# A change to a kernel

A Trainium2 kernel in raw Bass. Each change is traced through the code before it is run; then its result is given, and at the end why.

## The inputs

From the reference program:

~~~python
D_MODEL = 1024
BATCH = 1
SEQ = 1024
DEPTH = 2
DEC_BATCH = 8
DEC_SEQ = 4
PAST_LEN = 256
PAGE_SIZE = 128
N_MIXERS = 2
N_CONV_LAYERS = (DEPTH + 1) // 2
N_ATTN_LAYERS = DEPTH // 2
N_HEADS = 16
HEAD_DIM = D_MODEL // N_HEADS
CONV_WIDTH = 3
D_FF = 2816
Q_BLOCK = 128
NORM_EPS = 1e-6
SB_BIAS_MEAN = -6.0
kernel_name = "hybrid_shortconv_stickbreaking_convffn_step"
_drawn_inputs = setup_inputs
def setup_inputs(seed: int = 0) -> dict:
    key = jax.random.key(seed)
    ks = jax.random.split(key, 24)
    n_pages = PAST_LEN // PAGE_SIZE
    n_used = DEC_BATCH * n_pages
    n_pool = (5 * n_used + 3) // 4
    nrm = jax.random.normal
    f32 = jnp.float32
    d, w = D_MODEL, CONV_WIDTH
    perm = jax.random.permutation(ks[0], n_pool)[:n_used]
    page_table = perm.reshape(DEC_BATCH, n_pages).astype(jnp.int32)
    return {
        "x_prompt": nrm(ks[1], (BATCH, SEQ, d), f32),
        "x_sample": nrm(ks[2], (DEC_BATCH, DEC_SEQ, d), f32),
        "cache_k": nrm(ks[3], (N_ATTN_LAYERS, n_pool, PAGE_SIZE, N_HEADS, HEAD_DIM), f32),
        "cache_v": nrm(ks[4], (N_ATTN_LAYERS, n_pool, PAGE_SIZE, N_HEADS, HEAD_DIM), f32),
        "state_conv": nrm(ks[5], (N_CONV_LAYERS, DEC_BATCH, w - 1, d), f32),
        "state_ffn": nrm(ks[6], (DEPTH, DEC_BATCH, w - 1, D_FF), f32),
        "page_table": page_table,
        "norm_mix": 1.0 + 0.02 * nrm(ks[7], (DEPTH, d), f32),
        "norm_ffn": 1.0 + 0.02 * nrm(ks[8], (DEPTH, d), f32),
        "norm_final": 1.0 + 0.02 * nrm(ks[9], (d,), f32),
        "w_sc_in": nrm(ks[10], (N_CONV_LAYERS, d, 3 * d), f32) * d ** -0.5,
        "w_sc_dw": nrm(ks[11], (N_CONV_LAYERS, w, d), f32) * w ** -0.5,
        "w_sc_out": nrm(ks[12], (N_CONV_LAYERS, d, d), f32) * d ** -0.5,
        "w_qkv": nrm(ks[13], (N_ATTN_LAYERS, d, 3 * d), f32) * d ** -0.5,
        "w_o": nrm(ks[14], (N_ATTN_LAYERS, d, d), f32) * d ** -0.5,
        "sb_bias": SB_BIAS_MEAN + 0.5 * nrm(ks[19], (N_ATTN_LAYERS, N_HEADS), f32),
        "w_ffn_up": nrm(ks[15], (DEPTH, d, 2 * D_FF), f32) * d ** -0.5,
        "w_ffn_dw": nrm(ks[16], (DEPTH, w, D_FF), f32) * w ** -0.5,
        "b_ffn_dw": 0.01 * nrm(ks[17], (DEPTH, D_FF), f32),
        "w_ffn_down": nrm(ks[18], (DEPTH, D_FF, d), f32) * D_FF ** -0.5,
    }
def setup_inputs(seed=0):
    import zlib
    import numpy as np
    out = dict(_drawn_inputs(seed))
    spreads = {}
    factors = {'norm_final': 8.123,
     'sb_bias': 29.728,
     'b_ffn_dw': 8.0,
     'cache_k': 8.0,
     'cache_v': 8.0,
     'w_o': 8.0}
    for name, (base, spread) in spreads.items():
        noise = np.random.default_rng([zlib.crc32(name.encode()), seed]).standard_normal(out[name].shape)
        drawn = base * np.exp(spread * noise) if base else spread * noise
        out[name] = __import__('jax').numpy.asarray(drawn.astype(out[name].dtype))
    for name, factor in factors.items():
        out[name] = (out[name] * factor).astype(out[name].dtype)
    return out
~~~

## The kernel

This version passes the check below. Parts that the changes do not touch are left out, as marked.

~~~python
import concourse.bass as bass
from concourse import mybir
from contextlib import ExitStack
P = 128
D = 1024
KC = D // P
SEQ = 1024
NB, NT = 8, 4
NS = NB * NT
T = SEQ + NS
TJ = 3
TW = T // TJ
F = 2816
FC = F // P
CW = 3
H, DH = 16, 64
PAGES, PG = 2, 128
PAST = PAGES * PG
EPS = 1e-6
MASKED = -1e30
N_SC_IN, N_SC_OUT, N_FFN, N_QKV, N_WO = 3 * KC, KC, 3 * FC, 3 * KC, KC
T_SC_IN = 0
T_SC_OUT = T_SC_IN + N_SC_IN
T_FFN0 = T_SC_OUT + N_SC_OUT
T_QKV = T_FFN0 + N_FFN
T_WO = T_QKV + N_QKV
T_FFN1 = T_WO + N_WO
N_TILES = T_FFN1 + N_FFN
RAW, SPLIT = 2, 3
UNROLL = RAW * SPLIT
PAIRS = FC // 2
FFN_TRIPS = (PAIRS - 1) // 2
FFN_OUT = 4 * PAIRS + KC * PAIRS
TRIP_FILLS = 4 + KC
FULL = {}
FREE = {}
def _count():
    full, free = [0, 0], [0, 0]
    def phase(name, full0, full1, free0=None, free1=None):
        FULL[name] = tuple(full)
        FREE[name] = tuple(free)
        full[0] += full0
        full[1] += full1
        free[0] += full0 if free0 is None else free0
        free[1] += full1 if free1 is None else free1
# ... lines 46 to 57 left out
M_SC, M_FFN = 0, (KC, KC + FC)
H_SC_IN, H_SC_OUT, H_FFN0, H_QKV, H_WO, H_FFN1 = (KC * n for n in range(6))
QT = SEQ // P
TILE_ORDER = [QT - 1 - n for n in range(QT)]
STEPS = [(i, h) for i in TILE_ORDER for h in range(2)]
UNITS = [(j, first, min(4, i + 1 - first)) for j, (i, h) in enumerate(STEPS) for first in range(0, i + 1, 4)]
BY_ACT = [STEPS[j][0] >= 4 and first == 0 for j, first, n in UNITS]
N_STEPS, N_UNITS = len(STEPS), len(UNITS)
W_T = 4
AHEAD = W_T - 1
Y_BY_DVE = 5
def copied(u):
    return BY_ACT[u], sum(a == BY_ACT[u] for a in BY_ACT[:u + 1])
def first_unit(j):
    return min(u for u in range(N_UNITS) if UNITS[u][0] == j)
def turned_by(j):
    return 1 + max(u for u in range(N_UNITS) if UNITS[u][0] == j)
def build(nc, x_in, weights, taps_sc, taps_ffn, state_sc, state_ffn, gains, bias_heads, bias_rows,
# ... lines 76 to 78 left out
    ACT, ALU = mybir.ActivationFunctionType, mybir.AluOpType
    ds = bass.ds
    ctx = ExitStack()
    with ctx:
# ... lines 83 to 85 left out
        ctx.enter_context(nc.sbuf_tensor("arena", [P, arena // 4], f32))
        top = [base]
        def at(offset, name, shape, dt):
            return nc.alloc_sbuf_tensor_at(name, shape, dt, offset=offset)
        def size(shape, dt):
            n = 1
            for d in shape[1:]:
                n *= d
            return -(-n * (2 if dt == bf16 else 4) // 32) * 32
        def sb(name, shape, dt=f32):
            t = at(top[0], name, shape, dt)
            top[0] += size(shape, dt)
            assert top[0] <= base + arena, name
            return t
        x = sb("x", [P, KC, T])
        h_at = top[0]
        h_hi = sb("h_hi", [P, KC, T], f32r)
        h_lo = sb("h_lo", [P, KC, T], f32r)
        h_end = top[0]
        raw = [sb(f"raw{n}", [P, D]) for n in range(RAW)]
        w_hi = [sb(f"w_hi{n}", [P, D], f32r) for n in range(SPLIT)]
        w_lo = [sb(f"w_lo{n}", [P, D], f32r) for n in range(SPLIT)]
        mean = sb("mean", [P, P])
        ident = sb("ident", [P, P])
        ident_b = sb("ident_b", [P, P], bf16)
        diag_b = sb("diag_b", [P, P], bf16)
        new_b = sb("new_b", [P, NB // 2, NS], bf16)
        gain = sb("gain", [P, 5, KC])
        tap_sc = sb("tap_sc", [P, KC, CW + 1])
        tap_ffn = sb("tap_ffn", [P, 2 * FC, CW + 1])
        st_sc = sb("st_sc", [P, KC, NB, CW - 1])
        st_ffn = sb("st_ffn", [P, 2 * FC, NB, CW - 1])
        new_sc = sb("new_sc", [P, KC, (1 + NB) * (CW - 1)])
        bias_h = sb("bias_h", [P, 2, H])
# ... lines 120 to 136 left out
        top[0] = overlay
        a_hi = sb("a_hi", [P, 2, 2, T], f32r)
        a_lo = sb("a_lo", [P, 2, 2, T], f32r)
        assert top[0] == after_mixed
        q_t = sb("q_t", [P, T])
        k_t = sb("k_t", [P, T])
        v_t = sb("v_t", [P, T])
        v_rows = sb("v_rows", [P, QT, P])
        q_s = sb("q_s", [P, KC, NS])
        k_s = sb("k_s", [P, KC, NS])
        v_s = sb("v_s", [P, KC, NS])
        after_s = top[0]
        beta = [sb(f"beta{n}", [P, SEQ]) for n in range(2)]
        keep = [sb(f"keep{n}", [P, SEQ]) for n in range(2)]
        prod = sb("prod", [P, SEQ])
        w_t = [sb(f"w_t{n}", [P, 4, P]) for n in range(W_T)]
        top[0] = h_at
        page_k = [sb(f"page_k{n}", [P, KC, PAGES, PG]) for n in range(4)]
        page_v = [sb(f"page_v{n}", [P, PAGES, D]) for n in range(4)]
        assert top[0] <= h_end
        top[0] = after_mixed
        q_rows = [sb(f"q_rows{n}", [P, KC * (P + 2 * NT)]) for n in range(2)]
        assert top[0] <= after_s - 3 * size(q_s.shape, f32)
        top[0] = after_s
        v_new = sb("v_new", [NS, D])
        o_rows = sb("o_rows", [P, D])
        beta_s = [sb(f"beta_s{n}", [P, PAST + NS]) for n in range(2)]
        keep_s = [sb(f"keep_s{n}", [P, PAST + NS]) for n in range(2)]
# ... lines 165 to 167 left out
        bank = [ctx.enter_context(nc.psum_tensor(f"bank{n}", [P, 3 if n < 2 else 2, 512], f32)) for n in range(3)]
        out = [bank[0], bank[1]]
        spare = bank[2]
        def result(s):
            return out[s][:, :, 0:TW]
# ... lines 173 to 175 left out
        def sem(name):
            return ctx.enter_context(nc.semaphore(name))
        raw_loaded = [sem(f"raw_loaded{n}") for n in range(RAW)]
        w_high = sem("w_high")
        w_split = sem("w_split")
        w_used = sem("w_used")
        full = [sem("full0"), sem("full1")]
        taken = [sem("taken0"), sem("taken1")]
# ... lines 184 to 212 left out
        a_ready = sem("a_ready")
# ... lines 214 to 244 left out
        def _(sp):
            def load_tile(n, slot):
                sp.wait_ge(w_split, n + 1)
                sp.dma_start(raw[slot][:, :], weights[ds(n, 1), :, :].rearrange("o p n -> p (o n)")).then_inc(raw_loaded[slot], 16)
            sp.sem_inc(w_split, RAW)
            sp.sem_inc(s_scored, 2)
            sp.sem_inc(s_full, 2)
            load_tile(0, 0)
            for f in range(1, KC, 2):
                sp.dma_start(x[:, f, :], x_in[f, :, :]).then_inc(x_loaded[f], 16)
            load_tile(1, 1)
            sp.dma_start(tap_sc[:, :, :], taps_sc).then_inc(consts, 16)
            sp.dma_start(st_sc[:, :, :, :], state_sc).then_inc(state_loaded, 16)
            sp.dma_start(page_row[:, :], pages).then_inc(page_ids, 16)
            sp.dma_start(tap_ffn[:, :, :], taps_ffn).then_inc(consts, 16)
            sp.dma_start(ident[:, :], ident_in).then_inc(consts, 16)
            sp.dma_start(ident_b[:, :], ident_b_in).then_inc(consts, 16)
            sp.dma_start(diag_b[:, :], mask_diag).then_inc(consts, 16)
            for n in range(2, UNROLL):
                load_tile(n, n % RAW)
            sp.dma_start(new_b[:, :, :], mask_new).then_inc(consts, 16)
            sp.dma_start(bias_h[:, 0, :], bias_heads).then_inc(consts, 16)
            sp.dma_start(bias_r[:, 0:1], bias_rows).then_inc(consts, 16)
            sp.dma_start(st_ffn[:, :, :, :], state_ffn).then_inc(state_loaded, 16)
            early = T_WO + SPLIT + 1
            assert early % UNROLL == 0
            with sp.Fori(1, early // UNROLL) as i:
                for u in range(UNROLL):
                    load_tile(i * UNROLL + u, u % RAW)
            sp.wait_ge(page_ids, 16)
            sp.wait_ge(taken[0], FREE["qkv"][0] + 3 * (KC - 1) + 2 + 1)
            with sp.Fori(0, 2) as i:
                for pair in range(2):
                    def page(n, g):
                        return sp.value_load(page_row[0:1, ds(i * 8 + n * PAGES + g, 1)],
                                             min_val=0, max_val=cache_k.shape[0] - 1)
                    ids = [page(n, g) for n in (2 * pair, 2 * pair + 1) for g in range(PAGES)]
                    sp.wait_ge(s_scored, i * 2 + (pair + 1))
                    for n in (2 * pair, 2 * pair + 1):
                        for g in range(PAGES):
                            sp.dma_start(page_k[n][:, :, g, :],
                                         cache_k[ds(ids[n % 2 * PAGES + g], 1), :, :, :].rearrange("o p c t -> p (o c) t")).then_inc(page_k_in[n], 16)
                    sp.wait_ge(s_full, i * 2 + (pair + 1))
                    for n in (2 * pair, 2 * pair + 1):
                        for g in range(PAGES):
                            sp.dma_start(page_v[n][:, g, :],
                                         cache_v[ds(ids[n % 2 * PAGES + g], 1), :, :].rearrange("o p n -> p (o n)")).then_inc(page_v_in[n], 16)
            rest = N_TILES - early
            with sp.Fori(0, rest // UNROLL) as i:
                for u in range(UNROLL):
                    load_tile(i * UNROLL + (early + u), u % RAW)
            for n in range(rest - rest % UNROLL, rest):
                load_tile(early + n, n % RAW)
        @block.gpsimd
        def _(pool):
            def split_tile(n, slot, ring, nth):
                pool.wait_ge(raw_loaded[slot], nth * 16)
                pool.wait_ge(w_used, n + 1)
                pool.sem_inc(split_begun, 1)
                nc.gpsimd.tensor_copy(w_hi[ring][:, :], raw[slot][:, :]).then_inc(w_high, 1)
                pool.wait_ge(w_high, n + 1)
                nc.gpsimd.tensor_tensor(w_lo[ring][:, :], raw[slot][:, :], w_hi[ring][:, :].bitcast(f32),
                                        ALU.subtract).then_inc(w_split, 1)
            pool.sem_inc(w_used, SPLIT - 1)
            with pool.Fori(0, N_TILES // UNROLL) as i:
                for u in range(UNROLL):
                    split_tile(i * UNROLL + u, u % RAW, u % SPLIT, i * (UNROLL // RAW) + (u // RAW + 1))
            for n in range(N_TILES - N_TILES % UNROLL, N_TILES):
                split_tile(n, n % RAW, n % SPLIT, n // RAW + 1)
            for j in range(TJ):
                block = slice(j * TW, (j + 1) * TW)
                pool.wait_ge(rstd_made, 4 + j + 1)
                for f in range(Y_BY_DVE, KC):
                    if j == 0:
                        pool.wait_ge(y_gained, f + 1)
                    nc.gpsimd.tensor_tensor(y_rows[:, f, block], y_rows[:, f, block], rstd[:, block],
                                            ALU.mult).then_inc(y_by_pool, 1)
        @block.tensor
        def _(pe):
            def three(o, w, c0, hi, lo, first, last, counts=False):
                mm = nc.tensor.matmul(o, w_hi[w][:, c0:c0 + P], hi, start=first, stop=False)
                if counts:
                    mm.then_inc(w_used, 1)
                nc.tensor.matmul(o, w_hi[w][:, c0:c0 + P], lo, start=False, stop=False)
                return nc.tensor.matmul(o, w_lo[w][:, c0:c0 + P], hi, start=False, stop=last)
            def norm_sum(name, nth):
                pe.wait_ge(summed, KC * (nth + 1))
                pe.wait_ge(taken[0], FREE[name][0] + 1)
                for j in range(TJ):
                    mm = nc.tensor.matmul(out[0][:, j, 0:TW], mean[:, :], total[:, j * TW:(j + 1) * TW],
                                          start=True, stop=True)
                mm.then_inc(full[0], 1)
            def linear(tile, ring, s, fill, h_base=None, midway=None):
                pe.wait_ge(w_split, tile + (RAW + 1))
                pe.wait_ge(taken[s], fill + 1)
                for k in range(KC):
                    if h_base is not None:
                        pe.wait_ge(h_ready, h_base + k + 1)
                    for j in range(TJ):
                        mm = three(out[s][:, j, 0:TW], ring, k * P, h_hi[:, k, j * TW:(j + 1) * TW],
                                   h_lo[:, k, j * TW:(j + 1) * TW], k == 0, k == KC - 1,
                                   k == j == 0)
                    if k == 2 and midway is not None:
                        midway()
                mm.then_inc(full[s], 1)
            def tiles_of(name, tile0, h_base):
                for k in range(KC):
                    s = (k + 1) % 2
                    linear(tile0 + k, (tile0 + k) % SPLIT, s, FREE[name][s] + k // 2,
                           h_base if k == 0 else None)
            def up(tile, ring0, k0, name, trip, h_base=None, norm=None):
                for n in range(4):
                    s = (k0 + n + 1) % 2
                    linear(tile + n, (ring0 + n) % SPLIT, s, trip * TRIP_FILLS + (FREE[name][s] + (k0 + n) // 2),
                           h_base if n == 0 else None)
                    if n == 0 and norm is not None:
                        norm_sum(f"norm{norm}", norm)
            def down(tile, ring0, k0, name, trip, slot, group, early_release):
                order = [(f, kk) for f in range(KC) for kk in range(2)]
                if early_release:
                    order[-4:] = [(KC - 2, 0), (KC - 1, 0), (KC - 2, 1), (KC - 1, 1)]
                release = (KC - 2, 1) if early_release else (KC - 1, 1)
                for f, kk in order:
                    s = (k0 + f + 1) % 2
                    if f == 0:
                        pe.wait_ge(w_split, tile + (RAW + 1 + kk))
                        pe.wait_ge(a_ready, group * 2 + (3 + kk))
                    if kk == 0:
                        pe.wait_ge(taken[s], trip * TRIP_FILLS + (FREE[name][s] + (k0 + f) // 2 + 1))
                    for j in range(TJ):
                        mm = three(out[s][:, j, 0:TW], (ring0 + kk) % SPLIT, f * P,
                                   a_hi[:, slot, kk, j * TW:(j + 1) * TW],
                                   a_lo[:, slot, kk, j * TW:(j + 1) * TW], kk == 0, kk == 1,
                                   j == 0 and (f, kk) in (order[0], release))
                    if kk == 1:
                        mm.then_inc(full[s], 1)
            def ffn(layer):
                name = f"ffn{layer}"
                t0 = (T_FFN0, T_FFN1)[layer]
                g0 = layer * PAIRS
                up(t0, t0, 0, name, 0, (H_FFN0, H_FFN1)[layer], (1, 3)[layer])
                with pe.Fori(0, FFN_TRIPS) as i:
                    for n in range(2):
                        r0 = t0 + 4 + 6 * n
                        k0 = 4 + (4 + KC) * n
                        up(i * 12 + r0, r0, k0, name, i)
                        down(i * 12 + (r0 + 4), r0 + 4, k0 + 4, name, i, n, i * 2 + (g0 + n), n == 1)
                last = 4 + 6 * (PAIRS - 1)
                down(t0 + last, t0 + last, 4 + (4 + KC) * (PAIRS - 1), name, 0, 0, g0 + PAIRS - 1, False)
            pe.wait_ge(made, 1)
            def sc_in(trip, first):
                for n in range(6):
                    s = (n + 1) % 2
                    linear(trip * 6 + n, n % SPLIT, s, trip * 3 + (FREE["sc_in"][s] + n // 2),
                           H_SC_IN if first and n == 0 else None)
                    if first and n == 0:
                        norm_sum("norm0", 0)
            sc_in(0, True)
            with pe.Fori(1, KC // 2) as i:
                sc_in(i, False)
            tiles_of("sc_out", T_SC_OUT, H_SC_OUT)
            ffn(0)
            def scores(pair, j):
                i, h = STEPS[j]
                rows = slice(DH * h, DH * h + DH)
                pe.wait_ge(keep_done, pair * N_STEPS + (j + 1))
                width = P * (i + 1)
                for n0 in range(0, width, 512):
                    n1 = min(n0 + 512, width)
                    nc.tensor.matmul(score[j % 2][:, n0:n1], q_t[rows, i * P:(i + 1) * P], k_t[rows, n0:n1],
                                     start=True, stop=n1 < width)
                nc.tensor.matmul(score[j % 2][:, width - P:width], ident_b[:, :], diag_b[:, :],
                                 start=False, stop=True).then_inc(scored, 1)
            def unit_copied(pair, u):
                by_act, n = copied(u)
                if by_act:
                    pe.wait_ge(w_t_by_act, pair * sum(BY_ACT) + n)
                else:
                    pe.wait_ge(w_t_by_dve, pair * (N_UNITS - sum(BY_ACT)) + n)
            def turn(pair, u):
                j, first, n = UNITS[u]
                pe.wait_ge(weighed, pair * N_STEPS + (j + 2))
                if u >= 2:
                    unit_copied(pair, u - 2)
                for b in range(n):
                    mm = nc.tensor.transpose(turned[u % 2][:, b * P:(b + 1) * P],
                                             beta[j % 2][:, (first + b) * P:(first + b + 1) * P], ident[:, :])
                mm.then_inc(turn_done, 1)
            def values(pair, u):
                j, first, n = UNITS[u]
                i, h = STEPS[j]
                unit_copied(pair, u)
                for b in range(n):
                    mm = nc.tensor.matmul(attended[DH * h:DH * h + DH, i * P:(i + 1) * P],
                                          v_rows[:, first + b, DH * h:DH * h + DH], w_t[u % W_T][:, b, :],
                                          start=first + b == 0, stop=first + b == i)
                mm.then_inc(pv_done, 1)
            norm_sum("norm2", 2)
            with pe.Fori(0, KC) as c:
                tile = c * 3 + T_QKV
                f0 = c * 3 + FREE["qkv"][0]
                f1 = c * 2 + FREE["qkv"][1]
                def first_scores():
                    pe.wait_ge(taken[0], f0 + 2)
                    pe.wait_ge(taken[1], f1 + 2)
                    scores(c, 0)
                    scores(c, 1)
                pe.wait_ge(taken[1], f1 + 1)
                linear(tile, T_QKV % SPLIT, 0, f0, H_QKV)
                linear(tile + 1, (T_QKV + 1) % SPLIT, 1, f1)
                linear(tile + 2, (T_QKV + 2) % SPLIT, 0, f0 + 1, None, first_scores)
                for u in range(-AHEAD, N_UNITS):
                    ahead = u + AHEAD
                    if ahead < N_UNITS:
                        j, first, _ = UNITS[ahead]
                        if first == 0 and j + 2 < N_STEPS:
                            scores(c, j + 2)
                        turn(c, ahead)
                    if u == -AHEAD:
                        pe.wait_ge(taken[0], f0 + 3)
                        for b in range(QT):
                            mm = nc.tensor.transpose(attended[:, b * P:(b + 1) * P],
                                                     v_t[:, b * P:(b + 1) * P], ident[:, :])
                        mm.then_inc(v_turned, 1)
                    if u == 0:
                        pe.wait_ge(v_ready, c + 1)
                    if u >= 0:
                        values(c, u)
            pe.wait_ge(taken[0], FREE["wo"][0] + 1)
            pe.wait_ge(taken[1], FREE["wo"][1] + 1)
            for c in range(KC):
                mm = nc.tensor.transpose(score[1][0:NS, c * P:(c + 1) * P], v_s[:, c, :], ident[:, :])
            mm.then_inc(s_vturned, 1)
            def sample_scores(bp):
                pe.wait_ge(s_set, bp + 1)
                bank_s = out[1][:, bp % 2, :]
                for b in range(2):
                    slot, rows = 2 * (bp % 2) + b, slice(64 * b, 64 * b + 64)
                    pe.wait_ge(page_k_in[slot], (bp // 2 + 1) * 32)
                    for c in range(KC):
                        nc.tensor.matmul(bank_s[rows, 0:PAST], q_rows[bp % 2][:, c * P + 64 * b:c * P + 64 * b + 64],
# ... lines 486 to 492 left out
            def sample_turn(bp):
                pe.wait_ge(s_weighed, bp + 1)
                w = beta_s[bp % 2]
                for g in range(PAGES):
                    nc.tensor.transpose(out[1][:, 2, g * P:(g + 1) * P], w[:, g * P:(g + 1) * P], ident[:, :])
                nc.tensor.transpose(out[1][0:NS, 2, PAST:PAST + P], w[:, PAST:PAST + NS],
                                    ident[:, :]).then_inc(s_turned, 1)
            def sample_values(bp):
# ... lines 501 to 506 left out
                for b in range(2):
                    slot, rows = 2 * (bp % 2) + b, slice(64 * b, 64 * b + 64)
                    pe.wait_ge(page_v_in[slot], (bp // 2 + 1) * 32)
                    for half in range(2):
                        for g in range(PAGES):
                            mm = nc.tensor.matmul(out[0][rows, half, :], w_ts[:, g, rows],
                                                  page_v[slot][:, g, 512 * half:512 * half + 512], start=False,
                                                  stop=g == PAGES - 1, skip_group_check=True)
                mm.then_inc(s_full, 1)
            def sample_out(bp):
                pe.wait_ge(s_o_rows, bp + 1)
                pe.wait_ge(s_out, bp + 1)
                for c in range(KC):
                    mm = nc.tensor.transpose(score[1][:, c * P:(c + 1) * P], o_rows[:, c * P:(c + 1) * P], ident[:, :])
                mm.then_inc(s_o_turned, 1)
            sample_scores(0)
            pe.wait_ge(s_vnew, 1)
# ... lines 524 to 536 left out
        def _(act):
            def act_op(o, i, func=ACT.Copy, **kw):
                return nc.scalar.activation(o, i, func, **kw)
# ... lines 540 to 542 left out
            act.sem_inc(convolved, 2)
            def norm(nth, layer_before, k_before, h_first):
                act.preload_act_table(ACT.Sqrt)
                def ready(f):
                    if nth == 0:
                        act.wait_ge(x_loaded[f], 16)
                    else:
                        k = k_before + f
                        s = (k + 1) % 2
                        act.wait_ge(taken[s], FREE[layer_before][s] + k // 2 + 2)
                def high(f):
                    act_op(h_hi[:, f, :], x[:, f, :], scale=gain[:, nth, f:f + 1]).then_inc(h_high, 1)
                def gained(f):
                    act_op(y_rows[:, f, :], x[:, f, :], scale=gain[:, nth, f:f + 1]).then_inc(y_gained, 1)
                def root():
                    act.wait_ge(full[0], FULL[f"norm{nth}"][0] + 1)
                    act_op(total[:, :].rearrange("p (a b) -> p a b", a=TJ), result(0), ACT.Sqrt,
                           bias=eps[:, 0:1]).then_inc(taken[0], 1)
                def square_of(f):
                    if f >= 2:
                        act.wait_ge(summed, KC * nth + f - 1)
                    act_op(square[f % 2][:, :], x[:, f, :], ACT.Square).then_inc(squared, 1)
                for f in range(KC):
                    if nth in (1, 3) and f == KC - 1:
                        s = (k_before + f + 1) % 2
                        act.wait_ge(full[s], FULL[layer_before][s] + (k_before + f) // 2 + 1)
                        for g in range(KC - 1):
                            high(g)
# ... lines 571 to 592 left out
                if nth == 4:
                    act.wait_ge(full[0], FULL["norm4"][0] + 1)
                    for j in range(TJ):
                        act_op(total[:, j * TW:(j + 1) * TW], out[0][:, j, 0:TW], ACT.Sqrt,
                               bias=eps[:, 0:1]).then_inc(root_made, 1)
                elif nth != 2:
                    root()
            def split_mixed(before_last=None):
                for f in range(KC):
                    if f == KC - 1 and before_last is not None:
                        before_last()
                    act_op(h_hi[:, f, :], mixed[:, f, :]).then_inc(h_high, 1)
            def samples(m, par, states, kept):
                tokens = ext[par][:, CW - 1 + SEQ:CW - 1 + T].rearrange("p (b t) -> p b t", t=NT)
                act_op(smp[par][:, :, CW - 1:], tokens).then_inc(smp_full, 1)
                act_op(smp[par][:, :, 0:CW - 1], states).then_inc(smp_full, 1)
                act_op(kept[:, 0:CW - 1], ext[par][:, SEQ:SEQ + CW - 1]).then_inc(smp_full, 1)
                act_op(kept[:, CW - 1:].rearrange("p (b t) -> p b t", t=CW - 1),
                       tokens[:, :, NT - CW + 1:]).then_inc(smp_full, 1)
            def ffn_chunk(m, par, chunk, layer, k, trip, slot, group):
                name = f"ffn{layer}"
                s = (k + 1) % 2
                act.wait_ge(taken[s], trip * TRIP_FILLS + (FREE[name][s] + k // 2 + 2))
                samples(m, par, st_ffn[:, ds(chunk + layer * FC, 1), :, :].rearrange("p o b t -> p (o b) t"),
                        new_ffn[:, ds(chunk, 1), :].rearrange("p o t -> p (o t)"))
# ... lines 618 to 622 left out
                s = (k + 2) % 2
                act.wait_ge(taken[s], trip * TRIP_FILLS + (FREE[name][s] + (k + 1) // 2 + 2))
                if par == 0 and group is not None:
                    act.wait_ge(taken[0], group)
                act_op(a_hi[:, slot, par, :], y[par][:, :]).then_inc(a_high, 1)
            def ffn(layer):
                name = f"ffn{layer}"
                m0 = M_FFN[layer]
                for p in range(2):
                    ffn_chunk(m0 + p, p, p, layer, 2 * p, 0, 0, None)
                with act.Fori(0, FFN_TRIPS) as i:
                    for n in range(2):
                        k0 = (4 + KC) * n + 4
                        for p in range(2):
                            ffn_chunk(i * 4 + (m0 + 2 + 2 * n + p), p, i * 4 + (2 + 2 * n + p), layer,
                                      k0 + 2 * p, i, (n + 1) % 2, i * TRIP_FILLS + (FREE[name][0] + (k0 - 1) // 2 + 2))
                act.wait_ge(smp_full, 4 * (m0 + FC))
                act.dma_start(ffn_out[layer], new_ffn[:, :, :]).then_inc(stored, 16)
            act.wait_ge(gain_loaded, 16)
            act.wait_ge(made, 2)
# ... lines 643 to 647 left out
            with act.Fori(0, KC // 2) as i:
                for n in range(2):
# ... lines 650 to 652 left out
                    act.wait_ge(convolved, m + 1)
                    act.wait_ge(full[s], i * 3 + (FULL["sc_in"][s] + k // 2 + 1))
                    act_op(c_gate[n][:, :].rearrange("p (a b) -> p a b", a=TJ), result(s)).then_inc(taken[s], 1)
                    s = (k + 2) % 2
                    act.wait_ge(taken[s], i * 3 + (FREE["sc_in"][s] + (k + 1) // 2 + 2))
                    samples(m, n, st_sc[:, ds(m, 1), :, :].rearrange("p o b t -> p (o b) t"),
                            new_sc[:, ds(m, 1), :].rearrange("p o t -> p (o t)"))
            act.wait_ge(smp_full, 4 * KC)
            act.dma_start(conv_out, new_sc[:, :, :]).then_inc(stored, 16)
            act.wait_ge(full[0], FULL["sc_out"][0])
            act.wait_ge(taken[1], FREE["sc_out"][1] + 1)
            split_mixed(lambda: act.wait_ge(taken[0], FREE["sc_out"][0] + 1))
            norm(1, "sc_out", 0, False)
            act.preload_act_table(ACT.Silu)
# ... lines 667 to 671 left out
            with act.Fori(0, KC) as c:
                def new_tokens(dst, src):
                    act_op(dst[:, ds(c, 1), :].rearrange("p o t -> p (o t)"), src[:, SEQ:T]).then_inc(new_copied, 1)
                def sigmoids(j):
                    i, h = STEPS[j]
                    width = P * (i + 1)
                    act.wait_ge(scored, c * N_STEPS + (j + 1))
                    if j >= 2:
                        act.wait_ge(turn_done, c * N_UNITS + turned_by(j - 2))
                    act_op(beta[j % 2][:, 0:width], score[j % 2][:, 0:width], ACT.Sigmoid,
                           bias=bias_pair[:, 0, h:h + 1]).then_inc(beta_done, 1)
                    act.wait_ge(scanned, c * N_STEPS + (j + 1))
                    act_op(keep[j % 2][:, 0:width], score[j % 2][:, 0:width], ACT.Sigmoid, scale=-1.0,
                           bias=bias_pair[:, 1, h:h + 1]).then_inc(keep_done, 1)
                def copy_turned(u):
                    act.wait_ge(turn_done, c * N_UNITS + (u + 1))
                    if u >= W_T:
                        act.wait_ge(pv_done, c * N_UNITS + (u - W_T + 1))
                    n = UNITS[u][2]
                    act_op(w_t[u % W_T][:, 0:n, :].rearrange("p a b -> p (a b)"),
                           turned[u % 2][:, 0:n * P]).then_inc(w_t_by_act, 1)
                act.wait_ge(taken[0], c * 3 + (FREE["qkv"][0] + 2))
                act_op(bias_pair[:, :, :], bias_h[:, :, ds(c * 2, 2)]).then_inc(pair_bias_set, 1)
                new_tokens(q_s, q_t)
# ... lines 696 to 718 left out
            def sample_sigmoids(bp):
                act.wait_ge(s_scored, bp + 3)
                z = out[1][:, bp % 2, 0:PAST + NS]
                act_op(beta_s[bp % 2][:, :], z, ACT.Sigmoid, bias=bias_r[:, 0:1]).then_inc(s_beta, 1)
                act_op(keep_s[bp % 2][:, :], z, ACT.Sigmoid, scale=-1.0, bias=bias_r[:, 1:2]).then_inc(s_keep, 1)
            def sample_rows(bp):
                act.wait_ge(s_full, bp + 3)
                act_op(o_rows[:, :], attended).then_inc(s_o_rows, 1)
# ... lines 727 to 745 left out
        def _(dve):
            V = nc.vector
# ... lines 748 to 759 left out
            def wide(t):
                return t.rearrange("p (a b) -> p a b", a=TJ)
            def norm(nth, add, h_first):
                def low(f):
                    dve.wait_ge(h_high, H_BASE[nth] + f + 1)
                    V.scalar_tensor_tensor(h_lo[:, f, :], x[:, f, :], gain[:, nth, f:f + 1],
                                           h_hi[:, f, :].bitcast(f32), ALU.mult, ALU.subtract).then_inc(h_ready, 1)
                def sum_up(f):
                    n = KC * nth + f
                    dve.wait_ge(squared, n + 1)
                    if f == 0:
                        V.tensor_copy(total[:, :], square[0][:, :]).then_inc(summed, 1)
                    else:
                        dve.wait_ge(summed, n)
                        V.tensor_tensor(total[:, :], total[:, :], square[f % 2][:, :], ALU.add).then_inc(summed, 1)
# ... lines 775 to 800 left out
            H_BASE = {0: H_SC_IN, 1: H_FFN0, 2: H_QKV, 3: H_FFN1}
            def split_mixed(h_base):
                for f in range(KC):
                    dve.wait_ge(h_high, h_base + f + 1)
                    V.tensor_tensor(h_lo[:, f, :], mixed[:, f, :], h_hi[:, f, :].bitcast(f32),
                                    ALU.subtract).then_inc(h_ready, 1)
# ... lines 807 to 843 left out
            def add_x(f, name, k, trip):
                s = (k + 1) % 2
                dve.wait_ge(full[s], trip * TRIP_FILLS + (FULL[name][s] + k // 2 + 1))
                xx = x[:, f, :].rearrange("p (a b) -> p a b", a=TJ)
                V.tensor_tensor(xx, xx, result(s), ALU.add).then_inc(taken[s], 1)
            def ffn(layer):
                name = f"ffn{layer}"
                m0 = M_FFN[layer]
                def up(m, chunk, k0, trip, slot):
                    for p in range(2):
                        ffn_chunk(m + p, p, chunk + p, layer, k0 + 2 * p, trip, slot)
                def down(k0, trip):
                    for f in range(KC):
                        add_x(f, name, k0 + f, trip)
                up(m0, 0, 0, 0, 0)
                with dve.Fori(0, FFN_TRIPS) as i:
                    for n in range(2):
                        k0 = (4 + KC) * n + 4
                        up(i * 4 + (m0 + 2 + 2 * n), i * 4 + (2 + 2 * n), k0, i, (n + 1) % 2)
                        down(k0 + 4, i)
                return lambda f: add_x(f, name, FFN_OUT - KC + f, 0)
# ... lines 865 to 900 left out
                def take(dst, s, full_nth, scale=None):
                    dve.wait_ge(full[s], full_nth + 1)
                    if scale is None:
                        V.tensor_tensor(wide(dst[:, :]), result(s), wide(rstd[:, :]), ALU.mult).then_inc(taken[s], 1)
                    else:
                        V.scalar_tensor_tensor(wide(dst[:, :]), result(s), scale, wide(rstd[:, :]),
                                               ALU.mult, ALU.mult).then_inc(taken[s], 1)
                def copy_turned(u):
                    dve.wait_ge(turn_done, c * N_UNITS + (u + 1))
                    if u >= W_T:
                        dve.wait_ge(pv_done, c * N_UNITS + (u - W_T + 1))
                    n = UNITS[u][2]
                    V.tensor_copy(w_t[u % W_T][:, 0:n, :].rearrange("p a b -> p (a b)"),
                                  turned[u % 2][:, 0:n * P]).then_inc(w_t_by_dve, 1)
                def weigh(j):
                    i = STEPS[j][0]
                    width = P * (i + 1)
                    dve.wait_ge(beta_done, c * N_STEPS + (j + 1))
                    dve.wait_ge(keep_done, c * N_STEPS + (j + 3))
                    dve.wait_ge(weighed, c * N_STEPS + (j + 1))
                    back = keep[j % 2][:, width - 1:0:-1]
                    V.tensor_tensor_scan(prod[:, width - 1:0:-1], back, back, 1.0,
                                         ALU.mult, ALU.bypass).then_inc(scanned, 1)
                    dve.wait_ge(scanned, c * N_STEPS + (j + 3))
                    V.tensor_tensor(beta[j % 2][:, 0:width - 1], beta[j % 2][:, 0:width - 1], prod[:, 1:width],
                                    ALU.mult).then_inc(weighed, 1)
# ... lines 927 to 945 left out
            def sample_q(bp):
                if bp >= 2:
                    dve.wait_ge(s_scored, bp + 1)
                for h in range(2):
                    rows = slice(DH * h, DH * h + DH)
                    o = q_rows[bp % 2][rows, :].rearrange("p (c r) -> p c r", c=KC)[:, :, 0:P]
                    o = o.rearrange("p c (b r) -> p c b r", b=2)[:, :, :, h * NT:(h + 1) * NT]
                    q = q_s[rows, :, bp * 2 * NT:(bp + 1) * 2 * NT].rearrange("p c (b t) -> p c b t", b=2)
                    last = V.tensor_copy(o, q)
                last.then_inc(s_set, 1)
            def sample_weigh(bp):
                dve.wait_ge(s_beta, bp + 1)
                dve.wait_ge(s_keep, bp + 1)
                if bp:
                    dve.wait_ge(s_weighed, bp)
                n, w, back = PAST + NS, beta_s[bp % 2], keep_s[bp % 2][:, PAST + NS - 1:0:-1]
                V.tensor_tensor_scan(prod_s[:, n - 1:0:-1], back, back, 1.0, ALU.mult, ALU.bypass).then_inc(s_scan, 1)
                dve.wait_ge(s_scan, bp + 1)
                V.tensor_tensor(w[:, 0:n - 1], w[:, 0:n - 1], prod_s[:, 1:n], ALU.mult).then_inc(s_weighed, 1)
            def sample_copy(bp):
                dve.wait_ge(s_turned, bp + 1)
                V.tensor_copy(w_ts[:, 0:PAGES, :].rearrange("p a b -> p (a b)"), out[1][:, 2, 0:PAST])
                V.tensor_copy(w_ts[0:NS, PAGES, :], out[1][0:NS, 2, PAST:PAST + P]).then_inc(s_wt, 1)
            def sample_take(bp):
                dve.wait_ge(s_o_turned, bp + 1)
                for h in range(2):
                    rows = slice(DH * h, DH * h + DH)
                    o = mixed[rows, :, SEQ + bp * 2 * NT:SEQ + (bp + 1) * 2 * NT].rearrange("p c (b t) -> p c b t", b=2)
                    r = score[1][rows, :].rearrange("p (c b r) -> p c b r", c=KC, b=2)
                    for c in range(KC):
                        last = V.tensor_copy(o[:, c, :, :], r[:, c, :, 8 * c + 4 * h:8 * c + 4 * h + NT])
                last.then_inc(s_out, 1)
# ... lines 978 to 1007 left out
def kernel(**inputs):
# ... lines 1009 to 1013 left out
    def by_features(v):
        v = v.reshape(v.shape[:-1] + (v.shape[-1] // P, P))
        return np.moveaxis(np.moveaxis(v, -1, 0), -1, 1)
    def tiles(w, order):
        k, n = w.shape
        t = w.reshape(k // P, P, n // P, P).transpose(2, 1, 0, 3).reshape(n // P, P, k)
        return t[order]
    tokens = np.concatenate([a["x_prompt"].reshape(SEQ, D), a["x_sample"].reshape(NS, D)])
    chunks = np.arange(KC)
    sc_in = tiles(a["w_sc_in"][0], np.stack([KC + chunks, 2 * KC + chunks, chunks], 1).ravel())
    qkv = tiles(a["w_qkv"][0], np.stack([chunks, KC + chunks, 2 * KC + chunks], 1).ravel())
    def ffn(layer):
        hidden = np.arange(FC)
        up = tiles(a["w_ffn_up"][layer], np.stack([hidden, FC + hidden], 1).ravel())
        down = a["w_ffn_down"][layer].reshape(FC, P, D)
        rows = [up[0:4]]
        for g in range(1, PAIRS):
            rows += [up[4 * g:4 * g + 4], down[2 * g - 2:2 * g]]
        return rows + [down[FC - 2:]]
# ... lines 1033 to 1045 left out
    arrays = {
# ... lines 1047 to 1054 left out
        "bias_rows": np.tile(np.repeat(a["sb_bias"].reshape(H), NT), 2).reshape(P, 1),
# ... lines 1056 to 1067 left out
    args = {k: nc.dram_tensor(k, v.shape, mybir.dt.from_np(v.dtype), kind="ExternalInput").ap()
            for k, v in arrays.items()}
    args |= {k: nc.dram_tensor(k, shape, mybir.dt.float32, kind="ExternalOutput").ap() for k, shape in outs.items()}
    build(nc, **args)
    got = run_bass_kernel_spmd(nc, [arrays], core_ids=[0]).results[0]
    def by_tokens(v):
        v = v.reshape(D, T).T
        return v[:SEQ], v[SEQ:]
# ... lines 1076 to 1078 left out
    def states(v):
        v = v.transpose(2, 1, 0).reshape((1 + NB) * (CW - 1), -1)
        return v[:CW - 1], v[CW - 1:].reshape(NB, CW - 1, -1)
# ... lines 1082 to 1089 left out
~~~

## The check

Each version is built for the chip and then run in the instruction-level simulator with its race detector on. The run must end, and the outputs must be finite and agree with the reference within bounds. A version can fail by a data race, a semaphore race, a deadlock, NaN or inf, wrong values, a read of memory that it has not written, or a refusal by the build. The simulator fills memory that was never written with NaN and refuses most reads of bytes that still belong to an earlier tile.

## Change 1, to the kernel above

~~~diff
--- before.py
+++ after.py
@@ -26,8 +26,31 @@
 T_WO = T_QKV + N_QKV
 T_FFN1 = T_WO + N_WO
 N_TILES = T_FFN1 + N_FFN
-RAW, SPLIT = 2, 3
-UNROLL = RAW * SPLIT
+RAW, RING = 2, 3
+SLOTS = 4
+UNROLL = RAW * RING
+GROUP = 6
+def ffn_place(n):
+    for layer, t0 in enumerate((T_FFN0, T_FFN1)):
+        if t0 <= n < t0 + N_FFN:
+            return layer, n - t0
+    return None, n
+def slot_of(n):
+    layer, m = ffn_place(n)
+    if layer is None:
+        return (n - T_QKV + 2 if n >= T_QKV else n) % RING
+    r = (m - 4) % GROUP if 4 <= m < N_FFN - 2 else m % 4 % 2
+    up, down = ((0, 1), (2, 3)) if layer == 0 else ((1, 2), (0, 3))
+    return up[r % 2] if r < 4 else down[r - 4]
+def free_at(n):
+    layer, m = ffn_place(n)
+    if layer is None:
+        return n if n == T_QKV + 1 else n - 1
+    if m < 6:
+        return n
+    if m >= N_FFN - 2:
+        return n - 1
+    return (n - 2, n - 1, n, n, n - 3, n - 4)[(m - 4) % GROUP]
 PAIRS = FC // 2
 FFN_TRIPS = (PAIRS - 1) // 2
 FFN_OUT = 4 * PAIRS + KC * PAIRS
@@ -103,8 +126,11 @@
         h_lo = sb("h_lo", [P, KC, T], f32r)
         h_end = top[0]
         raw = [sb(f"raw{n}", [P, D]) for n in range(RAW)]
-        w_hi = [sb(f"w_hi{n}", [P, D], f32r) for n in range(SPLIT)]
-        w_lo = [sb(f"w_lo{n}", [P, D], f32r) for n in range(SPLIT)]
+        w_hi, w_lo = [], []
+        for n in range(SLOTS):
+            spare_slot = top[0]
+            w_hi.append(sb(f"w_hi{n}", [P, D], f32r))
+            w_lo.append(sb(f"w_lo{n}", [P, D], f32r))
         mean = sb("mean", [P, P])
         ident = sb("ident", [P, P])
         ident_b = sb("ident_b", [P, P], bf16)
@@ -149,6 +175,7 @@
         beta = [sb(f"beta{n}", [P, SEQ]) for n in range(2)]
         keep = [sb(f"keep{n}", [P, SEQ]) for n in range(2)]
         prod = sb("prod", [P, SEQ])
+        top[0] = spare_slot
         w_t = [sb(f"w_t{n}", [P, 4, P]) for n in range(W_T)]
         top[0] = h_at
         page_k = [sb(f"page_k{n}", [P, KC, PAGES, PG]) for n in range(4)]
@@ -266,7 +293,7 @@
             sp.dma_start(bias_h[:, 0, :], bias_heads).then_inc(consts, 16)
             sp.dma_start(bias_r[:, 0:1], bias_rows).then_inc(consts, 16)
             sp.dma_start(st_ffn[:, :, :, :], state_ffn).then_inc(state_loaded, 16)
-            early = T_WO + SPLIT + 1
+            early = T_WO + RING + 1
             assert early % UNROLL == 0
             with sp.Fori(1, early // UNROLL) as i:
                 for u in range(UNROLL):
@@ -297,20 +324,33 @@
                 load_tile(early + n, n % RAW)
         @block.gpsimd
         def _(pool):
-            def split_tile(n, slot, ring, nth):
-                pool.wait_ge(raw_loaded[slot], nth * 16)
-                pool.wait_ge(w_used, n + 1)
+            def split_tile(n, like, i=0, stride=0):
+                raw_n, w = like % RAW, slot_of(like)
+                pool.wait_ge(raw_loaded[raw_n], i * (16 * stride // RAW) + (like // RAW + 1) * 16)
+                pool.wait_ge(w_used, i * stride + (free_at(like) + RING - 1))
                 pool.sem_inc(split_begun, 1)
-                nc.gpsimd.tensor_copy(w_hi[ring][:, :], raw[slot][:, :]).then_inc(w_high, 1)
+                nc.gpsimd.tensor_copy(w_hi[w][:, :], raw[raw_n][:, :]).then_inc(w_high, 1)
                 pool.wait_ge(w_high, n + 1)
-                nc.gpsimd.tensor_tensor(w_lo[ring][:, :], raw[slot][:, :], w_hi[ring][:, :].bitcast(f32),
+                nc.gpsimd.tensor_tensor(w_lo[w][:, :], raw[raw_n][:, :], w_hi[w][:, :].bitcast(f32),
                                         ALU.subtract).then_inc(w_split, 1)
-            pool.sem_inc(w_used, SPLIT - 1)
-            with pool.Fori(0, N_TILES // UNROLL) as i:
-                for u in range(UNROLL):
-                    split_tile(i * UNROLL + u, u % RAW, u % SPLIT, i * (UNROLL // RAW) + (u // RAW + 1))
-            for n in range(N_TILES - N_TILES % UNROLL, N_TILES):
-                split_tile(n, n % RAW, n % SPLIT, n // RAW + 1)
+            def split_tiles(t0, count, unroll):
+                with pool.Fori(0, count // unroll) as i:
+                    for n in range(t0, t0 + unroll):
+                        split_tile(i * unroll + n, n, i, unroll)
+                for n in range(t0 + count - count % unroll, t0 + count):
+                    split_tile(n, n)
+            pool.sem_inc(w_used, RING - 1)
+            split_tiles(0, T_FFN0, UNROLL)
+            for t0, after in ((T_FFN0, T_QKV), (T_FFN1, N_TILES)):
+                for n in range(t0, t0 + 4 + GROUP):
+                    split_tile(n, n)
+                split_tiles(t0 + 4 + GROUP, N_FFN - 6 - GROUP, GROUP)
+                for n in range(after - 2, after):
+                    split_tile(n, n)
+                if after == T_QKV:
+                    for n in range(T_QKV, T_QKV + 2):
+                        split_tile(n, n)
+                    split_tiles(T_QKV + 2, T_FFN1 - T_QKV - 2, UNROLL)
             for j in range(TJ):
                 block = slice(j * TW, (j + 1) * TW)
                 pool.wait_ge(rstd_made, 4 + j + 1)
@@ -350,34 +390,29 @@
             def tiles_of(name, tile0, h_base):
                 for k in range(KC):
                     s = (k + 1) % 2
-                    linear(tile0 + k, (tile0 + k) % SPLIT, s, FREE[name][s] + k // 2,
+                    linear(tile0 + k, slot_of(tile0 + k), s, FREE[name][s] + k // 2,
                            h_base if k == 0 else None)
-            def up(tile, ring0, k0, name, trip, h_base=None, norm=None):
+            def up(tile, like, k0, name, trip, h_base=None, norm=None):
                 for n in range(4):
                     s = (k0 + n + 1) % 2
-                    linear(tile + n, (ring0 + n) % SPLIT, s, trip * TRIP_FILLS + (FREE[name][s] + (k0 + n) // 2),
+                    linear(tile + n, slot_of(like + n), s, trip * TRIP_FILLS + (FREE[name][s] + (k0 + n) // 2),
                            h_base if n == 0 else None)
                     if n == 0 and norm is not None:
                         norm_sum(f"norm{norm}", norm)
-            def down(tile, ring0, k0, name, trip, slot, group, early_release):
-                order = [(f, kk) for f in range(KC) for kk in range(2)]
-                if early_release:
-                    order[-4:] = [(KC - 2, 0), (KC - 1, 0), (KC - 2, 1), (KC - 1, 1)]
-                release = (KC - 2, 1) if early_release else (KC - 1, 1)
-                for f, kk in order:
+            def down(tile, like, k0, name, trip, slot, group):
+                for f in range(KC):
                     s = (k0 + f + 1) % 2
-                    if f == 0:
-                        pe.wait_ge(w_split, tile + (RAW + 1 + kk))
-                        pe.wait_ge(a_ready, group * 2 + (3 + kk))
-                    if kk == 0:
-                        pe.wait_ge(taken[s], trip * TRIP_FILLS + (FREE[name][s] + (k0 + f) // 2 + 1))
-                    for j in range(TJ):
-                        mm = three(out[s][:, j, 0:TW], (ring0 + kk) % SPLIT, f * P,
-                                   a_hi[:, slot, kk, j * TW:(j + 1) * TW],
-                                   a_lo[:, slot, kk, j * TW:(j + 1) * TW], kk == 0, kk == 1,
-                                   j == 0 and (f, kk) in (order[0], release))
-                    if kk == 1:
-                        mm.then_inc(full[s], 1)
+                    pe.wait_ge(taken[s], trip * TRIP_FILLS + (FREE[name][s] + (k0 + f) // 2 + 1))
+                    for kk in range(2):
+                        if f == 0:
+                            pe.wait_ge(w_split, tile + (RAW + 1 + kk))
+                            pe.wait_ge(a_ready, group * 2 + (3 + kk))
+                        for j in range(TJ):
+                            mm = three(out[s][:, j, 0:TW], slot_of(like + kk), f * P,
+                                       a_hi[:, slot, kk, j * TW:(j + 1) * TW],
+                                       a_lo[:, slot, kk, j * TW:(j + 1) * TW], kk == 0, kk == 1,
+                                       f == kk == 0 and j < 2)
+                    mm.then_inc(full[s], 1)
             def ffn(layer):
                 name = f"ffn{layer}"
                 t0 = (T_FFN0, T_FFN1)[layer]
@@ -388,14 +423,14 @@
                         r0 = t0 + 4 + 6 * n
                         k0 = 4 + (4 + KC) * n
                         up(i * 12 + r0, r0, k0, name, i)
-                        down(i * 12 + (r0 + 4), r0 + 4, k0 + 4, name, i, n, i * 2 + (g0 + n), n == 1)
+                        down(i * 12 + (r0 + 4), r0 + 4, k0 + 4, name, i, n, i * 2 + (g0 + n))
                 last = 4 + 6 * (PAIRS - 1)
-                down(t0 + last, t0 + last, 4 + (4 + KC) * (PAIRS - 1), name, 0, 0, g0 + PAIRS - 1, False)
+                down(t0 + last, t0 + last, 4 + (4 + KC) * (PAIRS - 1), name, 0, 0, g0 + PAIRS - 1)
             pe.wait_ge(made, 1)
             def sc_in(trip, first):
                 for n in range(6):
                     s = (n + 1) % 2
-                    linear(trip * 6 + n, n % SPLIT, s, trip * 3 + (FREE["sc_in"][s] + n // 2),
+                    linear(trip * 6 + n, n % RING, s, trip * 3 + (FREE["sc_in"][s] + n // 2),
                            H_SC_IN if first and n == 0 else None)
                     if first and n == 0:
                         norm_sum("norm0", 0)
@@ -450,9 +485,9 @@
                     scores(c, 0)
                     scores(c, 1)
                 pe.wait_ge(taken[1], f1 + 1)
-                linear(tile, T_QKV % SPLIT, 0, f0, H_QKV)
-                linear(tile + 1, (T_QKV + 1) % SPLIT, 1, f1)
-                linear(tile + 2, (T_QKV + 2) % SPLIT, 0, f0 + 1, None, first_scores)
+                linear(tile, slot_of(T_QKV), 0, f0, H_QKV)
+                linear(tile + 1, slot_of(T_QKV + 1), 1, f1)
+                linear(tile + 2, slot_of(T_QKV + 2), 0, f0 + 1, None, first_scores)
                 for u in range(-AHEAD, N_UNITS):
                     ahead = u + AHEAD
                     if ahead < N_UNITS:
~~~

### Trace

1. Hunks in order.
- Constants: `SPLIT` becomes `RING = 3`; `SLOTS = 4`, `GROUP = 6`, `slot_of` and `free_at` are new.
- `w_hi`/`w_lo`: four slots, interleaved; `spare_slot` is the start of slot 3.
- `w_t` moves from after `prod` onto slot 3.
- `early`: name only.
- GpSimd: `split_tile` takes its slot and `w_used` threshold from the new functions; the loops are cut into phases.
- PE `tiles_of`, `up`, qkv: slots by `slot_of`; `sc_in`: `n % RING`.
- PE `down`: plain order, two `w_used` increments at f = kk = 0, j = 0 and 1.

2. Bases: `T_SC_OUT`=24, `T_FFN0`=32, `T_QKV`=98, `T_WO`=122, `T_FFN1`=130, `N_TILES`=196. `early` = 126, divisible by 6. With the opening `sem_inc(w_used, 2)`, the wait `free_at + 2` asks that PE has made `free_at` tile increments. In `linear` an increment sits on the tile's first matmul. The Trainium skill's TensorE page says that matmuls start and complete in program order, so a tile's increment proves every earlier tile read.

3. Does the split loop visit each tile once, in order? `split_tiles(0, 32, 6)`: five trips cover 0..29, the tail 30, 31. FFN0: 32..41 singly, then 54 tiles in nine trips, 42..95, then 96, 97. Then 98, 99 and 30 tiles, 100..129. FFN1: 130..139, 140..193, 194, 195. For tile 48 (`like`=42, i=1) the raw wait is 48 + 22·16 = 400 = (48/2+1)·16. Parity survives because the unroll is even. The count closes at 196.

4. Outside the FFN, before tile 32: slot n%3, threshold n−1. Tile 0 waits for 1 against an initial 2. Tile 3 needs two started tiles, so tile 0 is finished. PE uses `n % RING` in `sc_in` and `slot_of(24+k)` in `sc_out`, the same slots.

5. Entry to FFN0, with m = n−32. m=0 goes to slot 0, last used by tile 30; 32 starts means tile 31 has begun, so 30 is done. m=1, slot 1, last user 31: 33 starts, tile 32 begun. m=2..5 reuse 0,1,0,1 with threshold n: for m=5, tile m=4 has begun, so m=3 is done.

6. Middle group, local m. Up tiles use 0,1,0,1, down tiles 2,3.
- r0: last user r2 at m−4; threshold m−2 is the start of r3 at m−3. Done.
- r1: last user r3 at m−4; threshold m−1 is the second increment of the previous down, which follows r3.
- r2, r3: last user m−2; threshold m is the start of m−1.
- r4: last user m−6; threshold m−3 is reached by r1 of the same group at m−4, after the whole previous down.
- r5: last user m−6; threshold m−4 is the start of r0 at m−5, which follows all of the previous down's reads.

7. Do two early increments in `down` overstate progress? They count r4 and r5 as started while both are still being read until f=7. The only thresholds that guard slots 2 and 3 are r4's and r5's, and those need increments from the following `up`. Nothing frees a down slot on the pair of early increments. The second increment also comes before PE's wait for r5's split, harmlessly for the same reason.

8. First down of FFN0: tile 40, slot 2, last used by tile 29; threshold 37, far past it. Tile 41, slot 3, has no earlier user. Last down: m=64 gives `64%4%2`=0, slot 0, last user m=60; threshold 63 is the first increment of the down at m=62, after m=61. m=65, slot 1, last user m=61; threshold 64 follows it. PE's `slot_of(t0+64+kk)` agrees.

9. FFN0 to qkv. Tile 98: slot 2, last user 94 (r4); threshold 97 is the start of tile 96's down, after 94 and 95. Tile 99: slot 0, last user 96; `free_at` returns 99, meaning tile 98 has begun, so the last down is over. Tile 100: slot 1, last user 97; threshold 99, same event. Tile 101: slot 2, threshold 100, tile 99 begun. PE's 2,0,1 repeats every three tiles, and `tiles_of` at 122 continues with (24+2)%3 = 2.

10. qkv/wo to FFN1. Layer 1 has up (1,2), down (0,3). Tile 130: slot 1, last user 127; 130 starts. Tile 131: slot 2, last user 128; ample. Tile 138: slot 0, last user 129; threshold 135. Later groups repeat step 6, and tiles 194, 195 in slots 1, 2 repeat step 8.

11. `w_t` on slot 3. Four tiles of 4·128·4 = 2048 B are 8192 B; slot 3 is 4096 + 4096 B, contiguous. Could an attention write meet a weight read? Slot 3's last FFN0 tile is 95. `copy_turned` on ACT and DVE waits for `turn_done` from a PE transpose issued after tile 95's matmuls, and PE completes in order. GpSimd's write of 95 precedes that read through `w_split`. GpSimd next writes slot 3 for tile 139 at 135 starts, when tile 134 has begun on PE, behind all `values` matmuls, which themselves waited in `unit_copied`. Both directions close. Within attention no tile has slot 3.

12. Circular waits? GpSimd splits in tile order; each threshold needs only starts of lower tiles: r2 needs r1 started, already split; r4 needs r1; r5 needs r0. `load_tile(n)` needs split n−2. `down` waits on `a_ready`, fed from fills of earlier `up`s. Before the page loads SP needs split 123, threshold 122, so tile 121 started, the last v tile; that needs no page. No cycle appears.

13. Removed `early_release` order. Bank order is still f = 0..7, alternating s, each with its `taken` wait before kk=0 and `full` after kk=1. ACT's `a_hi` overwrite waits on `taken[0]` for the f=7 fill, and f=7 is still last, so all reads of that slot are behind it. Each `three` starts only at kk=0, k-first, in its own bank j.

14. Space. In attention the slots grow by 8192 B and `w_t` leaves 8192 B, so that peak is unchanged. Persistent buffers and the FFN work buffers after `after_mixed` shift up by 8192 B; those lines are left out, so the total cannot be formed. Attention's area there was 12672+4096+3072+20480+8192 = 48512 B, so the other phase fits for certain if it needs at most 40320 B. The sample phase's printed buffers restart at `after_s` and lie below attention's end.

15. Weighing: every slot reuse has a threshold that proves its last reader done, and no wait closes a ring. The riskiest new access is `w_t` over slot 3, closed by `turn_done` on entry and by `w_used` at tile 139 on exit. The residue is the unseen FFN work space. Forecast: the version passes.

Verdict before the run: it passes the check (chance of passing: 88 in 100).

### Result

The version passed the check. It also gave the right result on a Trainium2 chip.

## Why change 1 passed

A near version failed with a data race:

~~~text
RaceCondition: Single-core race (core 0)
WRITE(w_hi0_54) without proper synchronization with prior op READ(w_hi0_54) which is PE instruction #2894, but this WRITE is only synchronized with PE instructions through #2890.
Prior Instruction I-3034 :  PE Matmult out=[dt.float32@bank1_set+1024:[[1536, 128], [1, 352]]] in=[dt.float32r@a_lo_95_set+704:[[4224, 128], [1, 352]], dt.float32r@w_hi0_54_set:[[1024, 128], [1, 128]]] start_tensor_calc=False stop_tensor_calc=False tile_size=(128, 128) tile_position=(0, 0) 
Current Instruction I-607 :  PL TensorCopy out=[dt.float32r@w_hi0_54_set:[[1024, 128], [1, 1024]]] in=[dt.float32@raw0_52_set:[[1024, 128], [1, 1024]]]  update:S[w_high]++1
~~~

From that version to this one (the hunks that bear on the fault; one other is left out):

~~~diff
--- before.py
+++ after.py
@@ -31,18 +31,25 @@
 UNROLL = RAW * RING
 GROUP = 6
+def ffn_place(n):
+    for layer, t0 in enumerate((T_FFN0, T_FFN1)):
+        if t0 <= n < t0 + N_FFN:
+            return layer, n - t0
+    return None, n
 def slot_of(n):
-    for t0 in (T_FFN1, T_FFN0):
-        if t0 <= n < t0 + N_FFN:
-            r = (n - t0) % GROUP
-            return r % 2 if r < 4 else r - 2
-    return (n - (T_QKV if n >= T_QKV else 0)) % RING
+    layer, m = ffn_place(n)
+    if layer is None:
+        return (n - T_QKV + 2 if n >= T_QKV else n) % RING
+    r = (m - 4) % GROUP if 4 <= m < N_FFN - 2 else m % 4 % 2
+    up, down = ((0, 1), (2, 3)) if layer == 0 else ((1, 2), (0, 3))
+    return up[r % 2] if r < 4 else down[r - 4]
 def free_at(n):
-    for t0 in (T_FFN1, T_FFN0):
-        if t0 <= n < t0 + N_FFN:
-            r = (n - t0) % GROUP
-            if n - t0 < GROUP or r in (2, 3):
-                return n
-            return n - 2
-    return n - 1
+    layer, m = ffn_place(n)
+    if layer is None:
+        return n if n == T_QKV + 1 else n - 1
+    if m < 6:
+        return n
+    if m >= N_FFN - 2:
+        return n - 1
+    return (n - 2, n - 1, n, n, n - 3, n - 4)[(m - 4) % GROUP]
 PAIRS = FC // 2
 FFN_TRIPS = (PAIRS - 1) // 2
@@ -336,9 +343,13 @@
             split_tiles(0, T_FFN0, UNROLL)
             for t0, after in ((T_FFN0, T_QKV), (T_FFN1, N_TILES)):
-                for n in range(t0, t0 + GROUP):
+                for n in range(t0, t0 + 4 + GROUP):
                     split_tile(n, n)
-                split_tiles(t0 + GROUP, N_FFN - GROUP, GROUP)
+                split_tiles(t0 + 4 + GROUP, N_FFN - 6 - GROUP, GROUP)
+                for n in range(after - 2, after):
+                    split_tile(n, n)
                 if after == T_QKV:
-                    split_tiles(T_QKV, T_FFN1 - T_QKV, UNROLL)
+                    for n in range(T_QKV, T_QKV + 2):
+                        split_tile(n, n)
+                    split_tiles(T_QKV + 2, T_FFN1 - T_QKV - 2, UNROLL)
             for j in range(TJ):
                 block = slice(j * TW, (j + 1) * TW)
~~~

The easiest break is a `down` tile's slot being refilled too early. `down` puts two `w_used` increments on f = kk = 0, at j = 0 and 1, while both of its tiles are read until f = 7. The next occupant must therefore wait for an increment after that `down`. In `free_at`, `(n - 2, n - 1, n, n, n - 3, n - 4)` does this: local tiles 14 and 15, next in the slots of 8 and 9, both wait until tile 10 has begun.

The near version counted its groups as `r = (n - t0) % GROUP`, four tiles out of step. Down tiles 8 and 9 got r = 2, 3 and slots 0, 1; tile 12 got r = 0, slot 0 and `return n - 2`, which tile 9's early increment meets.

The message fits. The read takes `w_hi0` at offset 0 and `a_lo` at +704, the f = 0, kk = 0, j = 2 middle matmul of a `down`. If #2890 is the increment at j = 1, that read is four matmuls later, #2894. The writer is likely local tile 12 or a later tile with r = 0; the layer and trip are not named.

The rule comes from the code's counts and the message. The Trainium skill's TensorE page, on matmuls completing in program order, supports the repaired waits.

The trace in hindsight. Steps 6 and 7 decided it.

Step 6 is false in "reached by r1 of the same group at m−4": for m = 14 the threshold is 11 starts, and tile 10 is r0. Step 12 repeats it in "r4 needs r1"; it is r0. The release is still after the whole previous `down`.

Step 7 is false in "The only thresholds that guard slots 2 and 3 are r4's and r5's". Tile 98 enters slot 2 with threshold 97, met by tile 96's first early increment; its last reader, 94, is already finished. Layer 1 uses slots 0 and 3 for `down` and slot 2 for `up`.

Step 14's space doubt, left open over unprinted lines, is settled by the build; step 12's absence of a cycle is confirmed by the run. Step 14 is also loose in "restart at `after_s`": `page_k` and `page_v` start at `h_at` and `q_rows` at `after_mixed`, though all of them still lie below attention's end.

To carry over. When a release count is moved to the start of a block that keeps reading its weights, line up the slot pattern with the real order of tiles and check that each next occupant waits for an increment after the block's last read.
